# A change to a kernel

A Trainium2 kernel in raw Bass. Each change is traced through the code before it is run; then its result is given, and at the end why.

## The inputs

From the reference program:

~~~python
D_MODEL = 2048
BATCH = 1
SEQ = 512
DEPTH = 1
DEC_BATCH = 8
DEC_SEQ = 1
PAST_LEN = 2048
PAGE_SIZE = 128
D_POOL = D_MODEL // 2
POOL_WINDOWS = (2, 4, 8, 16)
N_POOL_GROUPS = len(POOL_WINDOWS)
POOL_GROUP = D_POOL // N_POOL_GROUPS
POOL_MAX = max(POOL_WINDOWS)
D_ATTN = D_MODEL - D_POOL
HEAD_DIM = 64
N_HEADS = D_ATTN // HEAD_DIM
DILATED_PATTERNS = ((128, 1), (512, 4), (2048, 16))
WIN_MAX = max(w for w, _ in DILATED_PATTERNS)
BAND_BLOCK = 128
D_IN = 2 * D_POOL + 4 * D_ATTN
RMS_EPS = 1e-6
kernel_name = 'hybrid_pool_dilated_swa_step'
_drawn_inputs = setup_inputs
def setup_inputs(seed: int = 0) -> dict:
    key = jax.random.key(seed)
    ks = jax.random.split(key, 12)
    l_win = min(WIN_MAX, PAST_LEN)
    f32 = jnp.float32
    return {
        'x_prompt': jax.random.normal(ks[0], (BATCH, SEQ, D_MODEL), f32),
        'x_sample': jax.random.normal(ks[1], (DEC_BATCH, DEC_SEQ, D_MODEL), f32),
        'state_pool': jax.random.normal(ks[2], (DEPTH, DEC_BATCH, POOL_MAX - 1, D_POOL), f32),
        'cache_k_win': jax.random.normal(ks[3], (DEPTH, DEC_BATCH, l_win, N_HEADS, HEAD_DIM), f32),
        'cache_v_win': jax.random.normal(ks[4], (DEPTH, DEC_BATCH, l_win, N_HEADS, HEAD_DIM), f32),
        'norm_g': 1.0 + 0.05 * jax.random.normal(ks[5], (DEPTH, D_MODEL), f32),
        'w_in': jax.random.normal(ks[6], (DEPTH, D_MODEL, D_IN), f32) * D_MODEL ** -0.5,
        'pool_w': jax.random.normal(ks[7], (DEPTH, N_POOL_GROUPS, POOL_GROUP, POOL_GROUP), f32) * POOL_GROUP ** -0.5,
        'pool_scale': 1.0 + 0.1 * jax.random.normal(ks[8], (DEPTH, D_POOL), f32),
        'w_out': jax.random.normal(ks[9], (DEPTH, D_POOL + D_ATTN, D_MODEL), f32) * (D_POOL + D_ATTN) ** -0.5,
        'final_norm_g': 1.0 + 0.05 * jax.random.normal(ks[10], (D_MODEL,), f32),
    }
def setup_inputs(seed=0):
    import zlib
    import numpy as np
    out = dict(_drawn_inputs(seed))
    spreads = {}
    factors = {}
    for name, (base, spread) in spreads.items():
        noise = np.random.default_rng([zlib.crc32(name.encode()), seed]).standard_normal(out[name].shape)
        drawn = base * np.exp(spread * noise) if base else spread * noise
        out[name] = __import__('jax').numpy.asarray(drawn.astype(out[name].dtype))
    for name, factor in factors.items():
        out[name] = (out[name] * factor).astype(out[name].dtype)
    return out
~~~

## The kernel

This version passes the check below. Parts that the changes do not touch are left out, as marked.

~~~python
from contextlib import ExitStack
import concourse.bass as bass
import numpy as np
from concourse import mybir
from concourse.alu_op_type import AluOpType as ALU
F32 = mybir.dt.float32
F32R = mybir.dt.float32r
ACT = mybir.ActivationFunctionType
AX_X = mybir.AxisListType.X
P = 128
D_MODEL = 2048
SEQ = 512
NB = 8
NT = SEQ + NB
HT = NT // 2
D_HALF = 1024
HEADS, E = 16, 64
PAIRS = HEADS // 2
# ... lines 19 to 22 left out
KT = D_MODEL // P
# ... lines 24 to 26 left out
NCH = 18
COL_OF = (2048, 3072, 4096, 0, 1024, 5120)
QT = SEQ // P
PARTS = P // NB
POS_T = (8, 6, 6)
POS = sum(POS_T) + 1
POS_AT = ((0, 8), (8, 14), (14, POS))
LW = 16 + SEQ + 16 * NB
ARENA = 15760
SCALE = float(E) ** -0.5
# ... lines 37 to 45 stand in the diff
class Plan:
    def __init__(self, qk, s, kn, ur, kq, ns, pt, vm, vr, av, pick, mix, gate):
        self.qk, self.s, self.kn, self.ur = qk, s, kn, ur
# ... lines 49 to 57 stand in the diff
    [0, 128, 512, 512, 16, POS * HEADS, 64, 4, NB]).tolist()
def constants():
# ... lines 60 to 78 left out
    sb = ds[:, :, None].astype(np.float32) * slopes + neg_log(cs)[:, :, None]
# ... lines 80 to 85 left out
def layer_step(nc, x_prompt, x_sample, state_pool, cache_k, cache_v, norm_g, w_in, pool_w,
               pool_scale, w_out, final_g, consts, y_prompt, y_sample, pool_state_p, k_win_p,
               v_win_p, pool_state_s, k_new, v_new):
    with ExitStack() as ctx:
        def sb(name, shape, dt=F32):
            return ctx.enter_context(nc.sbuf_tensor(name, shape, dt))
        def bank(name):
            return ctx.enter_context(nc.psum_tensor(name, [P, 512], F32))
        def sem(name):
            return ctx.enter_context(nc.semaphore(name))
# ... lines 96 to 112 left out
        pss_out = pool_state_s.rearrange("l b s c -> (l b) s c")
        pss_in = state_pool.rearrange("l b s c -> (l b) s c")
# ... lines 115 to 120 stand in the diff
        w_lo = sb("w_lo", [P, SLOTS, CK, P], F32R)
        q_hl = sb("q_hl", [P, SEQ], F32R)
        k_hh = sb("k_hh", [P, SEQ], F32R)
        k_ll = sb("k_ll", [P, SEQ], F32R)
        pt_hi = sb("pt_hi", [P, QT, SEQ], F32R)
        pt_lo = sb("pt_lo", [P, QT, SEQ], F32R)
# ... lines 127 to 132 stand in the diff
        tab = sb("tab", [P, C_END])
        rstd_bc = sb("rstd_bc", [P, NT])
        stat = sb("stat", [P, 40])
        pscale = sb("pscale", [P, PAIRS])
        small = sb("small", [P, 4 + 3 * NB])
        arena = sb("arena", [P, ARENA])
# ... lines 139 to 162 left out
        z_gp = [take(NT), take(NT)]
# ... lines 164 to 167 left out
        attn = take(NT)
        th = take(NT)
        vv = take(POS * P)
# ... lines 171 to 174 left out
        ns_s = take(2 * POS)
        p_s = take(2 * POS)
        av = take(P)
# ... lines 178 to 181 left out
        mix_in = [kk[:, NT * i:NT * i + NT] for i in range(5)] + [z_q]
        take = carver()
        take(POS * P + NT)
# ... lines 185 to 187 left out
        y_t = [mix_in[0], mix_in[1]]
        ss_y = mix_in[2][:, 0:5 * KT].rearrange("p (t d) -> p t d", t=5)
        sq_junk, sq_wide = mix_in[3][:, 0:P], mix_in[3][:, P:3 * P]
# ... lines 191 to 197 stand in the diff
        def after_split(i):
            return SPLIT_ORDER.index(i) + 1
        ss, ms, sd, rstd = stat[:, 0:5], stat[:, 5:10], stat[:, 10:15], stat[:, 15:20]
        nmax, den, rden = stat[:, 20:24], stat[:, 24:28], stat[:, 28:32]
        least, den_s = small[:, 0:2], small[:, 2:4]
# ... lines 203 to 226 left out
        w_used = sem("w_used")
# ... lines 228 to 230 left out
        qk_split = sem("qk_split")
        qk_rows_t, qk_rows_c = sem("qk_rows_t"), sem("qk_rows_c")
# ... lines 233 to 256 left out
        pool_mixed = sem("pool_mixed")
        k_in, v_in = sem("k_in"), sem("v_in")
        kq_prod, kq_sum = sem("kq_prod"), sem("kq_sum")
        ns_done, ex_s, stats_t, least_done = (
            sem("ns_done"), sem("ex_s"), sem("stats_t"), sem("least_done"))
        away_done, away_exp, combined = sem("away_done"), sem("away_exp"), sem("combined")
# ... lines 263 to 275 stand in the diff
        y_scaled = sem("y_scaled")
        half_done, half_out, half_turned = sem("half_done"), sem("half_out"), sem("half_turned")
# ... lines 278 to 282 left out
        IN_TILES = 6 * PAIRS
        IN_CHUNKS = NCH * PAIRS
        OUT_CHUNKS = 3 * KT
        def due(step):
            pr, j = divmod(step, NCH)
            if pr > PAIRS:
# ... lines 289 to 319 left out
        def _(sp):
# ... lines 321 to 346 left out
            def load_past(dst, rows, pr, t, done):
                lo = POS_AT[t][0]
                to = dst[:, P * lo:P * (lo + POS_T[t])].rearrange("p (s x) -> p s x", x=P)
                sp.dma_start(to, rows[t][:, :, P * pr:P * pr + P]).then_inc(done, 16)
            def load_keys(pr, t):
                if t == 0 and pr > 0:
                    sp.wait_ge(kq_sum, 3 * pr)
                load_past(kk, k_rows, pr, t, k_in)
            def load_values(pr, t):
                if t == 0 and pr > 0:
                    sp.wait_ge(av_done, pr)
                load_past(vv, v_rows, pr, t, v_in)
# ... lines 359 to 376 stand in the diff
                sp.dma_start(x_res[q][:, 0:SEQ].rearrange("p (t x) -> p t x", t=QT),
# ... lines 378 to 381 left out
            for step in range(IN_CHUNKS + OUT_CHUNKS):
                if step + 3 < IN_CHUNKS + OUT_CHUNKS:
                    load_chunk(step + 3)
                for pr, j, p in due(step):
                    if j == 8:
                        sp.dma_start(st_nat[0:NB * HIST, :],
                                     st[:, P * pr:P * pr + P]).then_inc(st_in, 16)
# ... lines 389 to 396 stand in the diff
                        sp.wait_ge(v_nat_c, pr + 1)
                        sp.dma_start(v_out[:, :, P * pr:P * pr + P],
                                     v_nat.rearrange("p (t x) -> p t x", t=QT)).then_inc(kv_st, 16)
                    if j == p.kn + 3:
# ... lines 401 to 403 left out
                n = step - IN_CHUNKS
# ... lines 405 to 420 stand in the diff
                if n >= 0:
# ... lines 422 to 427 left out
            for h in range(2):
                for i, part in enumerate((slice(0, D_HALF), slice(D_HALF, D_MODEL))):
# ... lines 430 to 433 left out
            sp.wait_ge(f_out_s, 1)
# ... lines 435 to 442 stand in the diff
            pe.wait_ge(id_in, 16)
# ... lines 444 to 458 left out
            def chunk(n):
# ... lines 460 to 464 left out
                else:
# ... lines 466 to 468 left out
                    elif c == 0 and t == 2:
                        pe.wait_ge(pool_mixed, PAIRS)
                        pe.wait_ge(o_done, 2 * PAIRS)
                    elif c == 0:
# ... lines 473 to 476 left out
                if n >= IN_CHUNKS and c == 2:
                    order = (13, 14, 11, 12, 15)
                for k in order:
# ... lines 480 to 486 stand in the diff
                            mm = pe.matmul(dst[h][:, 0:HT], w, m[:, k, HT * h:HT * h + HT],
# ... lines 488 to 497 left out
                mm.then_inc(w_used, 1)
            def half_chunk(d, c, h):
                n = IN_CHUNKS + OUT_N[d, c]
# ... lines 501 to 513 left out
            def score(pr, h, u):
                pe.wait_ge(qk_split, 2 * pr + h + 1)
                if u == 0 and h == 0 and pr >= 2 and pr % 2 == 0:
                    pe.wait_ge(pool_mixed, pr)
# ... lines 518 to 680 left out
        def _(act):
# ... lines 682 to 691 left out
            def square_x(t):
# ... lines 693 to 695 left out
                act.activation(junk_l[t % 2], x_nat[:, t, :], ACT.Square,
                               accum_out=ss_x[:, t, 0:1]).then_inc(sq_a, 1)
# ... lines 698 to 704 left out
            for k in range(KT):
                act.wait_ge(x_turned, k + 1)
                act.activation(mov_hi[:, k, 0:SEQ], x_banks[k % 4][:, :], ACT.Copy,
                               scale=g_t[:, k:k + 1]).then_inc(x_hi_done, 1)
                if k in (5, 10):
                    split_hi(k // 5)
            def qk_hi(pr, h):
                own, other = own_other(h)
# ... lines 713 to 717 left out
                act.activation(k_hh[other, :], z_k[own, 0:SEQ], ACT.Copy).then_inc(qk_hi_done, 1)
            def exps(pr, h, u):
                for i, at in UNITS[u]:
# ... lines 721 to 723 left out
                    act.activation(pb_, pb_, ACT.Exp, scale=-1.0, bias=nmax[:, i:i + 1],
                                   accum_out=den[:, i:i + 1]).then_inc(exped, 1)
# ... lines 726 to 741 left out
            def side(pr, h):
                own, other = own_other(h)
# ... lines 744 to 746 left out
                act.activation(o_side[own, :], ps_o[other, :], ACT.Copy).then_inc(side_done, 1)
            def early(pr, j, p):
# ... lines 749 to 756 left out
                    norm_unit(pr, 1, j - s1 - 2)
                if j == p.qk[0]:
# ... lines 759 to 773 stand in the diff
                        act.wait_ge(mean_done, 3 * pr)
                        act.wait_ge(u_rows_t, pr)
                    act.activation(
                        lev[0][:, 16 + SEQ:LW].rearrange("p (b s) -> p b s", b=NB)[:, :, 0:HIST],
                        ps_m[:, P:P + NB * HIST].rearrange("p (b s) -> p b s", b=NB),
                        ACT.Copy).then_inc(st_c, 1)
                    if pr > 0:
                        act.wait_ge(av_done, pr)
                    act.activation(vv[:, P * (POS - 1):P * POS], ps_m[:, 0:P],
                                   ACT.Copy).then_inc(v_rows_c, 1)
                if j == 7:
                    act.wait_ge(qk_rows_t, pr + 1)
# ... lines 786 to 788 left out
                    act.activation(kk[:, P * (POS - 1):P * POS], ps_m[:, P:2 * P],
                                   ACT.Copy).then_inc(qk_rows_c, 1)
                if j == 11:
                    act.wait_ge(v_nat_t, pr + 1)
                    act.activation(v_nat, ps_m[:, :], ACT.Copy).then_inc(v_nat_c, 1)
                if j == p.kn + 1:
                    act.wait_ge(k_nat_t, pr + 1)
                    act.activation(k_nat, ps_m[:, :], ACT.Copy).then_inc(k_nat_c, 1)
                if j == p.ur + 1:
                    act.wait_ge(u_rows_t, pr + 1)
                    if pr > 0:
                        act.wait_ge(us_st, 16 * pr)
                        act.wait_ge(up_st, 16 * pr)
                    act.activation(u_rows[0:NB, 1, :], ps_m[0:NB, P:2 * P], ACT.Copy)
                    act.activation(u_rows[0:HIST, 0, :], ps_m[0:HIST, 0:P],
                                   ACT.Copy).then_inc(u_rows_c, 1)
                if j == 17:
                    act.wait_ge(mean_done, 3 * pr + 3)
                    if pr >= 2:
# ... lines 808 to 813 stand in the diff
                    act.wait_ge(qk_rows_t, pr + 1)
                elif pr > 0:
                    act.wait_ge(st_t, pr)
                z = (z_q, z_k, z_v)[i]
                act.activation(z_rep[i % 2].rearrange("p (b a) -> p b a", b=NB),
                               z[:, SEQ:NT].unsqueeze(2).to_broadcast([P, NB, PARTS]),
                               ACT.Copy).then_inc(spread_done, 1)
            def late(pr, j, p):
# ... lines 822 to 827 stand in the diff
                    exps(pr, 1, j - s1 - 1)
# ... lines 829 to 832 left out
                if j == p.ns + 1:
                    act.wait_ge(away_done, pr + 1)
                    act.activation(away[0:2, :], away[0:2, :], ACT.Exp,
                                   scale=-1.0).then_inc(away_exp, 1)
                if j == 9 and pr % 2 == 1:
                    act.wait_ge(pw_in, 16 * (pr // 2) + 16)
                    act.activation(pw_hi[:, :, :], pw_raw, ACT.Copy).then_inc(pw_hi_done, 1)
                if j == 12:
# ... lines 841 to 843 left out
                    for h, at in ((0, 0), (1, 3 * E)):
                        a = act.activation(
                            v_hl[:, :, at:at + E],
                            v_nat.rearrange("p (t h e) -> p t h e", t=QT, h=2)[:, :, h],
                            ACT.Copy)
                    a.then_inc(v_hi_done, 1)
                if j == 16:
# ... lines 851 to 853 left out
                    act.activation(th, z_gp[pr % 2], ACT.Tanh).then_inc(gp_tanh, 1)
                if j == p.gate - 1:
                    act.wait_ge(tile_out, 6 * pr + 8)
                    act.wait_ge(gp_gate, pr + 1)
                    act.activation(th, z_ga, ACT.Tanh).then_inc(ga_tanh, 1)
# ... lines 859 to 865 stand in the diff
                    act.wait_ge(pool_mixed, PAIRS - 12 + i)
                c = 0 if i < 6 else (1 if i < 11 else 2)
                act.wait_ge(w_used, IN_CHUNKS - 1 + c)
                act.activation(mov_hi[:, i, :], branch_tile(i), ACT.Copy).then_inc(m_hi_done, 1)
            def y_out(d):
# ... lines 871 to 877 stand in the diff
                act.activation(y_t[q][:, 0:HT], lo[:, 0:HT], ACT.Copy)
                act.activation(y_t[q][:, HT:NT], hi[:, 0:HT], ACT.Copy).then_inc(yt_done, 1)
            def y_square(d):
                act.wait_ge(y_added, d + 1)
                for t in range(QT + 1):
                    n = P if t < QT else NB
                    cols = slice(P * d, P * d + P)
                    src = y[:, t, cols] if t < QT else y_s[0:NB, cols]
                    if not (d == 0 and t == 0):
                        act.wait_ge(y_sq, 5 * d + t)
                    act.activation(sq_junk[0:n, :], src, ACT.Square,
                                   accum_out=ss_y[0:n, t, d:d + 1]).then_inc(y_sq, 1)
            for step in range(IN_CHUNKS + OUT_CHUNKS):
# ... lines 891 to 893 left out
                if step == 5:
                    act.wait_ge(rs_turned, 1)
                    act.activation(rstd_bc[:, 0:SEQ], ps_s[:, :], ACT.Copy)
                    act.activation(rstd_bc[:, SEQ:NT], ps_m[:, 0:NB], ACT.Copy).then_inc(rstd_in, 1)
                for pr, j, p in due(step):
                    early(pr, j, p)
                if 0 < step < IN_CHUNKS + OUT_CHUNKS - 2:
                    split_hi(step + 2)
                if step == 1:
                    act.wait_ge(g_turned, 2)
                    act.activation(x_smp[0:NB, :], x_smp[0:NB, :], ACT.Square,
                                   accum_out=ss_x[0:NB, QT, 0:1]).then_inc(sq_p, 1)
# ... lines 906 to 912 left out
                for pr, j, p in due(step):
# ... lines 914 to 935 stand in the diff
                    act.activation(stat[:, 36:37], stat[:, 35:36], ACT.Sqrt)
# ... lines 937 to 939 left out
            def half_evict(d, h):
# ... lines 941 to 944 left out
                act.activation(y_t[q][:, HT * h:HT * h + HT], out_bank(d)[h][:, 0:HT],
                               ACT.Copy).then_inc(half_out, 1)
            def half_squares(h):
                cols = slice(P * (KT - 2), D_MODEL)
                act.wait_ge(half_added, 2 * h + 2)
                for i, t in enumerate((0,) if h == 0 else (2, QT)):
# ... lines 951 to 954 left out
                    src = y[:, t, cols] if t < QT else y_s[0:NB, cols]
                    act.activation(sq_wide[0:n, :], src, ACT.Square,
                                   accum_out=ss_y[0:n, t, KT - 2:KT - 1]).then_inc(half_sq, 1)
            for h in range(2):
# ... lines 959 to 967 left out
                for part in (slice(0, D_HALF), slice(D_HALF, D_MODEL)):
                    act.activation(y[:, t, part], y[:, t, part], ACT.Copy,
                                   scale=rstd[:, t:t + 1]).then_inc(f_out_a, 1)
        @block.gpsimd
        def _(pool):
# ... lines 973 to 981 left out
            pool.dma_start(pss_out[:, 0:HIST - 1, :], pss_in[:, 1:HIST, :]).then_inc(hist_st, 16)
            new_pos = slice(P * (POS - 1), P * POS)
            def send_k_row(pr):
                pool.wait_ge(qk_rows_c, pr + 1)
                pool.dma_start(kn_out[:, P * pr:P * pr + P], kk[0:P:PARTS, new_pos]).then_inc(kn_st, 16)
# ... lines 987 to 992 stand in the diff
                pool.dma_start(pss_out[:, HIST - 1, cols], u_rows[0:NB, 1, :]).then_inc(us_st, 16)
                pool.dma_start(psp_out[:, cols], u_rows[0:HIST, 0, :]).then_inc(up_st, 16)
            for pr in range(PAIRS):
                if pr > 0:
# ... lines 997 to 1008 stand in the diff
                own = slice(2 * h, 2 * h + 2)
# ... lines 1010 to 1020 left out
        def _(dve):
# ... lines 1022 to 1032 left out
            def split_lo(n):
# ... lines 1034 to 1037 left out
                dve.tensor_tensor(to_lo[:, 0:hi - lo, :], w_raw[:, n % SLOTS, 0:hi - lo, :],
                                  to_hi[:, 0:hi - lo, :].bitcast(F32),
                                  ALU.subtract).then_inc(w_lo_done, 1)
# ... lines 1041 to 1051 left out
            dve.tensor_tensor(mov_lo[:, :, SEQ:NT], xg, mov_hi[:, :, SEQ:NT].bitcast(F32),
                              ALU.subtract).then_inc(x_lo_done, 1)
# ... lines 1054 to 1071 left out
            def qk_lo(pr, h):
                own, other = own_other(h)
# ... lines 1074 to 1079 left out
                o.then_inc(qk_split, 1)
            def head_bias(pr, h):
# ... lines 1082 to 1085 left out
                dve.scalar_tensor_tensor(out=nbias, in0=tab[:, C_DIST:C_DIST + SEQ],
                                         scalar=tab[:, C_SLOPE + 2 * pr + h:C_SLOPE + 2 * pr + h + 1],
                                         in1=tab[:, C_NLOG:C_NLOG + SEQ], op0=ALU.mult,
                                         op1=ALU.add).then_inc(bias_done, 1)
            def bias_unit(pr, h, u):
# ... lines 1091 to 1095 left out
                for i, at in UNITS[u]:
                    n = P * (i + 1)
                    dve.tensor_tensor_reduce(out=pbuf[r % 2][:, at:at + n],
                                             in0=ps_s[:, at:at + n], in1=nbias[:, SEQ - n:SEQ],
                                             scale=1.0, scalar=3e38, op0=ALU.add, op1=ALU.min,
                                             accum_out=nmax[:, i:i + 1]).then_inc(biased, 1)
# ... lines 1102 to 1105 left out
            def p_lo(pr, h, u):
                dve.wait_ge(pt_hi_done, 6 * pr + 3 * h + u + 1)
                for i, at in UNITS[u]:
                    blk = (slice(None), slice(0, i + 1), slice(P * i, P * i + P))
                    o = dve.tensor_tensor(pt_lo[blk],
                                          ps_t[:, at:at + P * (i + 1)].rearrange(
                                              "p (j x) -> p j x", j=i + 1),
                                          pt_hi[blk].bitcast(F32), ALU.subtract)
                o.then_inc(pt_split, 1)
# ... lines 1115 to 1121 stand in the diff
            def keys(pr, t):
                lo, hi = POS_AT[t]
# ... lines 1124 to 1132 left out
                dve.tensor_reduce(sc_s[:, 2 * lo:2 * hi], k.rearrange("p (x e) -> p x e", e=E),
                                  AX_X, ALU.add).then_inc(kq_sum, 1)
            def sample_bias(pr):
# ... lines 1136 to 1139 left out
                for h in range(2):
                    o = dve.tensor_tensor_reduce(out=ns_s[:, h::2], in0=sc_s[:, h::2],
                                                 in1=sbt[:, :, 2 * pr + h], scale=1.0, scalar=3e38,
                                                 op0=ALU.add, op1=ALU.min,
                                                 accum_out=least[:, h:h + 1])
                o.then_inc(ns_done, 1)
            def values(pr, t):
                lo, hi = POS_AT[t]
                dve.wait_ge(v_in, 48 * pr + 48)
                dve.wait_ge(ex_s, pr + 1)
                if t == 2:
                    dve.wait_ge(v_rows_c, pr + 1)
                    dve.wait_ge(vn_st, 16 * pr + 16)
                n = 2 * (hi - lo)
# ... lines 1154 to 1165 stand in the diff
                return a.unsqueeze(2).to_broadcast([2, NB, PARTS])
            def part_least(pr):
                mins = by_seq(ps_m[0:2, 0:P])
                dve.wait_ge(stats_t, pr + 1)
                dve.tensor_reduce(least_all, mins, AX_X, ALU.min).then_inc(least_done, 1)
                dve.wait_ge(least_done, pr + 1)
                dve.tensor_tensor(by_seq(away[0:2, :]), mins, spread(least_all),
                                  ALU.subtract).then_inc(away_done, 1)
            def part_share(pr):
# ... lines 1175 to 1181 left out
                dve.tensor_reduce(total, by_seq(share[0:2, :]), AX_X, ALU.add).then_inc(combined, 1)
# ... lines 1183 to 1185 left out
                dve.tensor_tensor(by_seq(share[0:2, :]), by_seq(away[0:2, :]), spread(r_total),
                                  ALU.mult).then_inc(share_done, 1)
# ... lines 1188 to 1193 left out
                                  ps_m[:, 0:2].unsqueeze(2).to_broadcast([P, 2, NB]),
                                  ALU.mult).then_inc(own_done, 1)
# ... lines 1196 to 1203 stand in the diff
                                          ALU.mult)
                o.then_inc(mixed, 1)
            def level(pr, i):
                src = lev[0] if i == 0 else lev[1 + (i - 1) % 2]
# ... lines 1208 to 1217 left out
                dve.tensor_tensor(dst[:, 16:LW], src[:, 16:LW], src[:, 16 - s:LW - s],
                                  ALU.add).then_inc(lev_done, 1)
            def mix_pool(g, dt):
# ... lines 1221 to 1229 left out
                o.then_inc(pool_mixed, 1)
            def early(pr, j, p):
# ... lines 1232 to 1243 left out
                if j == 12:
                    if pr > 0:
                        dve.wait_ge(u_rows_t, pr)
                    take_tile(n + 11, 1, [
                        (lev[0][:, 16:16 + HT], 0, 0, HT),
# ... lines 1249 to 1256 stand in the diff
                        dve.wait_ge(mixed, pr)
                    take_tile(n + 17, 1, whole(z_ga), 0.5)
                if pr % 2 == 1 and j - 1 in p.mix:
                    mix_pool(pr // 2, p.mix.index(j - 1))
                if j == p.pick:
# ... lines 1262 to 1274 left out
                if j == p.ns + 1:
                    part_least(pr)
                if j == p.pt:
# ... lines 1278 to 1285 stand in the diff
                    qk_lo(pr, 1)
# ... lines 1287 to 1292 left out
                if j == 12:
                    dve.wait_ge(v_hi_done, pr + 1)
                    vn = v_nat.rearrange("p (t x) -> p t x", t=QT)
                    for h in range(2):
                        vh = v_hl[:, :, 3 * E * h:3 * E * h + E].bitcast(F32)
                        o = dve.tensor_tensor(v_hl[:, :, E * (1 + h):E * (2 + h)],
                                              vn[:, :, E * h:E * h + E], vh, ALU.subtract)
# ... lines 1300 to 1302 left out
                for t in range(3):
                    if j == p.kq[t]:
                        keys(pr, t)
                if j == p.kq[2]:
                    sample_bias(pr)
# ... lines 1308 to 1315 stand in the diff
                                      ALU.subtract).then_inc(pw_split, 1)
                g = pr // 2
# ... lines 1318 to 1321 left out
                if j == 16:
# ... lines 1323 to 1332 left out
                    dve.scalar_tensor_tensor(out=pooled[:, SEQ:NT], in0=total[:, samp],
                                             scalar=iw, in1=lev[0][:, samp], op0=ALU.mult,
                                             op1=ALU.subtract).then_inc(mean_done, 1)
                    dve.wait_ge(mean_done, 3 * pr + 2)
                    dve.tensor_tensor(pooled[:, 0:16], t16, lev[0][:, 16:32],
                                      ALU.subtract).then_inc(mean_done, 1)
                if j == 17:
                    dve.wait_ge(pooled_hi_done, pr + 1)
                    dve.tensor_tensor(pooled_lo[:, pr % 2, :], pooled_at(pr),
                                      pooled_hi[:, pr % 2, :].bitcast(F32),
                                      ALU.subtract).then_inc(pooled_split, 1)
                    dve.wait_ge(gp_tanh, pr + 1)
                    dve.scalar_tensor_tensor(out=z_gp[pr % 2], in0=th, scalar=1.0, in1=z_gp[pr % 2],
                                             op0=ALU.add, op1=ALU.mult).then_inc(gp_gate, 1)
# ... lines 1347 to 1355 left out
            def branch_lo(i):
                dve.wait_ge(m_hi_done, after_split(i))
                dve.tensor_tensor(mov_lo[:, i, :], branch_tile(i), mov_hi[:, i, :].bitcast(F32),
                                  ALU.subtract).then_inc(m_split, 1)
            def add_res(d):
                q = d % 3
                if d == 0:
                    for s in (kn_st, vn_st, us_st, up_st):
                        dve.wait_ge(s, 16 * PAIRS)
# ... lines 1365 to 1369 left out
                dve.tensor_tensor(y_s[0:NB, cols], ps_m[0:NB, 0:P],
                                  x_res[q][0:NB, SEQ:SEQ + P], ALU.add).then_inc(y_added, 1)
# ... lines 1372 to 1378 left out
            for step in range(IN_CHUNKS + OUT_CHUNKS):
# ... lines 1380 to 1386 left out
                if step == 2:
                    dve.wait_ge(sq_pm, QT)
                    dve.tensor_reduce(ss_x[:, 3, 0:1], junk_p, AX_X, ALU.add).then_inc(ss_done, 1)
                if step == 3:
                    dve.wait_ge(sq_a, 3)
                    dve.wait_ge(ss_done, 1)
                    dve.tensor_reduce(ss, ss_x, AX_X, ALU.add).then_inc(ss_done, 1)
                    dve.wait_ge(ss_done, 2)
                    dve.tensor_scalar(ms, ss, 1.0 / D_MODEL, EPS, ALU.mult, ALU.add).then_inc(ms_done, 1)
# ... lines 1396 to 1400 left out
                for pr, j, p in due(step):
# ... lines 1402 to 1427 stand in the diff
                        scale_y(d)
            def half_add(d, h):
# ... lines 1430 to 1435 left out
                o = dve.tensor_tensor(
# ... lines 1437 to 1439 left out
                    ALU.add)
# ... lines 1441 to 1444 left out
            def half_square(h):
                src = y[:, 2 * h + 1, P * (KT - 2):D_MODEL]
                dve.wait_ge(half_added, 2 * h + 2)
                dve.tensor_tensor_reduce(out=sq_wide_v, in0=src, in1=src, scale=1.0, scalar=0.0,
                                         op0=ALU.mult, op1=ALU.add,
                                         accum_out=ss_y[:, 2 * h + 1, KT - 2:KT - 1]
# ... lines 1451 to 1465 left out
            for h in range(2):
# ... lines 1467 to 1472 left out
                dve.tensor_reduce(ss[:, own], ss_y[:, own, :], AX_X, ALU.add).then_inc(f_sum, 1)
# ... lines 1474 to 1488 left out
def kernel(**inputs):
# ... lines 1490 to 1493 left out
    for name in INS:
        a = np.ascontiguousarray(inputs[name])
        arrays[f"in_{name}"] = a
        args.append(nc.dram_tensor(f"in_{name}", a.shape, mybir.dt.from_np(a.dtype),
                                   kind="ExternalInput").ap())
# ... lines 1499 to 1505 left out
~~~

## The check

Each version is built for the chip and then run in the instruction-level simulator with its race detector on. The run must end, and the outputs must be finite and agree with the reference within bounds. A version can fail by a data race, a semaphore race, a deadlock, NaN or inf, wrong values, a read of memory that it has not written, or a refusal by the build. The simulator fills memory that was never written with NaN and refuses most reads of bytes that still belong to an earlier tile.

## Change 1, to the kernel above

~~~diff
--- before.py
+++ after.py
@@ -37,9 +37,9 @@
 EPS = 1e-6
 MASKED = 1e30
 OUT_K = (0, 1, 2, 3, 4, 5, 8, 9, 10, 11, 12, 6, 7, 13, 14, 15)
-SPLIT_ORDER = (0, 1, 2, 3, 4, 5, 6, 7, 8, 9, 10, 13, 14, 11, 12, 15)
-RELOADED = (0, 1, 2, 3, 4, 5, 6, 7, 8, 9, 10, 13, 14)
-MIX_BUFS = 6
+SPLIT_ORDER = (0, 1, 2, 11, 12, 15)
+RELOADED = (0, 1, 2)
+STAGED = (8, 9, 10, 3, 11, 12, 4, 5, 13, 14)
 OUT_SEQ = tuple((d, c) for c in range(3) for d in range(3)) + tuple(
     (d, c) for d in range(3, KT) for c in range(3))
 OUT_N = {dc: n for n, dc in enumerate(OUT_SEQ)}
@@ -49,9 +49,9 @@
         self.kq, self.ns, self.pt, self.vm, self.vr, self.av = kq, ns, pt, vm, vr, av
         self.pick, self.mix, self.gate = pick, mix, gate
 USUAL = Plan(qk=(7, 12), s=(8, 13), kn=13, ur=15, kq=(17, 18, 19), ns=20, pt=22,
-             vm=(20, 21, 21), vr=22, av=24, pick=25, mix=(19, 21), gate=20)
-FINAL = Plan(qk=(7, 11), s=(8, 12), kn=13, ur=14, kq=(9, 10, 11), ns=15, pt=17,
-             vm=(12, 13, 14), vr=15, av=18, pick=20, mix=(17, 18), gate=19)
+             vm=(20, 21, 21), vr=(22, 23), av=24, pick=25, mix=(19, 21), gate=20)
+FINAL = Plan(qk=(7, 11), s=(8, 12), kn=13, ur=14, kq=(8, 9, 10), ns=17, pt=19,
+             vm=(13, 14, 14), vr=(18, 20), av=20, pick=21, mix=(17, 18), gate=19)
 PLANS = (USUAL,) * (PAIRS - 1) + (FINAL,)
 UNITS = (((0, 0), (1, 128)), ((2, 0),), ((3, 0),))
 C_ID, C_DIST, C_NLOG, C_SLOPE, C_SB, C_INV, C_IW, C_OWN, C_END = np.cumsum(
@@ -115,6 +115,8 @@
         yp = y_prompt.rearrange("b (t p) d -> (b p) t d", p=P)
         ys_out = y_sample.rearrange("b s d -> (b s) d")
         mix_dram = nc.dram_tensor("mix_scratch", [KT, P, NT], F32, kind="Internal").ap()
+        hi_dram = nc.dram_tensor("hi_scratch", [KT, P, NT], F32, kind="Internal").ap()
+        lo_dram = nc.dram_tensor("lo_scratch", [KT, P, NT], F32, kind="Internal").ap()
         mov_hi = sb("mov_hi", [P, KT, NT], F32R)
         mov_lo = sb("mov_lo", [P, KT, NT], F32R)
         w_hi = sb("w_hi", [P, SLOTS, CK, P], F32R)
@@ -127,6 +129,8 @@
         v_hl = sb("v_hl", [P, QT, 4 * E], F32R)
         pooled_hi = sb("pooled_hi", [P, 2, NT], F32R)
         pooled_lo = sb("pooled_lo", [P, 2, NT], F32R)
+        stg_hi = sb("stg_hi", [P, NT], F32R)
+        stg_lo = sb("stg_lo", [P, NT], F32R)
         pw_hi = sb("pw_hi", [P, 2, 256], F32R)
         pw_lo = sb("pw_lo", [P, 2, 256], F32R)
         w_raw = sb("w_raw", [P, SLOTS, CK, P])
@@ -191,7 +195,7 @@
         sq_wide_v = mix_in[4][:, 0:2 * P]
         def branch_tile(i):
             if i in RELOADED:
-                return mix_in[RELOADED.index(i) % MIX_BUFS]
+                return mix_in[RELOADED.index(i)]
             return {11: z_gp[0], 12: z_gp[1], 15: attn}[i]
         def pooled_at(pr):
             return lev[2 - pr // 2 % 2][:, 16:16 + NT]
@@ -263,13 +267,16 @@
         share_done, share_t, own_done = sem("share_done"), sem("share_t"), sem("own_done")
         spread_done = sem("spread_done")
         pv_s = sem("pv_s")
+        av_add = sem("av_add")
         av_done = sem("av_done")
         av_sum = sem("av_sum")
         attn_gated, mixed = sem("attn_gated"), sem("mixed")
-        mix_st, pmix_st = sem("mix_st"), sem("pmix_st")
+        pmix_st = sem("pmix_st")
+        stg_hi_done, stg_split, stg_st = sem("stg_hi_done"), sem("stg_split"), sem("stg_st")
+        mov_in = {i: sem(f"mov_in{i}") for i, k in enumerate(OUT_K) if k in STAGED}
         kn_st, vn_st, us_st, up_st = sem("kn_st"), sem("vn_st"), sem("us_st"), sem("up_st")
         kv_st, hist_st = sem("kv_st"), sem("hist_st")
-        mix_back = [sem(f"mix_back{i}") for i in range(MIX_BUFS)]
+        mix_back = [sem(f"mix_back{i}") for i in range(len(RELOADED))]
         m_hi_done, m_split = sem("m_hi_done"), sem("m_split")
         yt_done, y_turned, y_added, y_sq = sem("yt_done"), sem("y_turned"), sem("y_added"), sem("y_sq")
         xr_in = [sem(f"xr_in{i}") for i in range(3)]
@@ -359,18 +366,17 @@
             def reload(i):
                 k = OUT_K[i]
                 r = RELOADED.index(i)
-                if k < PAIRS:
-                    sp.wait_ge(pmix_st, 16 * (k // 2 * 2 + 2))
-                else:
-                    sp.wait_ge(mix_st, 16 * (k - PAIRS + 1))
                 if r == 0:
+                    sp.wait_ge(pmix_st, 16 * len(RELOADED))
                     sp.wait_ge(kq_sum, 3 * PAIRS)
-                if r == 5:
-                    sp.wait_ge(qk_rows_t, PAIRS)
-                    sp.wait_ge(qk_split, 2 * PAIRS)
-                if r >= MIX_BUFS:
-                    sp.wait_ge(m_split, after_split(RELOADED[r - MIX_BUFS]))
-                sp.dma_start(mix_in[r % MIX_BUFS], mix_dram[k]).then_inc(mix_back[r % MIX_BUFS], 16)
+                sp.dma_start(mix_in[r], mix_dram[k]).then_inc(mix_back[r], 16)
+            def load_split(i):
+                k = OUT_K[i]
+                c = 0 if i < 6 else (1 if i < 11 else 2)
+                sp.wait_ge(stg_st, 32 * len(STAGED))
+                sp.wait_ge(w_used, IN_CHUNKS - 1 + c)
+                sp.dma_start(mov_hi[:, i, :].bitcast(F32), hi_dram[k]).then_inc(mov_in[i], 16)
+                sp.dma_start(mov_lo[:, i, :].bitcast(F32), lo_dram[k]).then_inc(mov_in[i], 16)
             def load_res(d):
                 q = d % 3
                 cols = slice(P * d, P * d + P)
@@ -389,8 +395,8 @@
                         if pr % 2 == 1:
                             sp.dma_start(pw_raw, pw[pr // 2:pr // 2 + 1].rearrange(
                                 "a p c d -> (a p) c d")).then_inc(pw_in, 16)
-                    if j in (6, 7, 8):
-                        load_keys(pr, j - 6)
+                    if j in (5, 6, 7):
+                        load_keys(pr, j - 5)
                     if j in (10, 11, 12):
                         load_values(pr, j - 10)
                     if j == 14:
@@ -405,16 +411,10 @@
                 if n == -4:
                     for r in range(3):
                         reload(RELOADED[r])
-                if n == -3:
-                    reload(RELOADED[3])
-                if n == -2:
-                    reload(RELOADED[4])
-                    reload(RELOADED[5])
-                if n in (0, 1, 2, 3):
-                    for r in range(6, len(RELOADED))[2 * n:2 * n + 2]:
-                        reload(RELOADED[r])
+                for i in {-1: (3, 4, 5), 0: (6, 7, 8), 1: (9, 10), 2: (13, 14)}.get(n, ()):
+                    load_split(i)
                 if n == 7:
-                    sp.wait_ge(m_split, KT)
+                    sp.wait_ge(m_split, len(SPLIT_ORDER))
                     sp.wait_ge(kv_st, 32 * PAIRS)
                     for e in range(3):
                         load_res(e)
@@ -435,8 +435,8 @@
             sp.dma_start(ys_out, y_s[0:NB, :]).then_inc(f_st, 16)
             sp.wait_ge(f_st, 16 * (2 * QT + 1))
             for s, n in ((kv_st, 2 * PAIRS), (kn_st, PAIRS), (vn_st, PAIRS),
-                         (us_st, PAIRS), (up_st, PAIRS), (hist_st, 1), (mix_st, PAIRS - 1),
-                         (pmix_st, PAIRS - 2)):
+                         (us_st, PAIRS), (up_st, PAIRS), (hist_st, 1),
+                         (pmix_st, len(RELOADED)), (stg_st, 2 * len(STAGED))):
                 sp.wait_ge(s, 16 * n)
         @block.tensor
         def _(pe):
@@ -480,7 +480,10 @@
                     if n < 3:
                         pe.wait_ge(x_lo_done, k + 2)
                     if n >= IN_CHUNKS and t < 3:
-                        pe.wait_ge(m_split, after_split(k))
+                        if k in mov_in:
+                            pe.wait_ge(mov_in[k], 32)
+                        else:
+                            pe.wait_ge(m_split, after_split(k))
                     whi, wlo = (w[:, k - lo, :] for w in w_at(n))
                     for i, (w, m) in enumerate(((whi, mov_hi), (whi, mov_lo), (wlo, mov_hi))):
                         for h in range(2):
@@ -759,15 +762,6 @@
                     qk_hi(pr, 0)
                 if j == p.qk[1]:
                     qk_hi(pr, 1)
-                if j == p.kq[2] + 1:
-                    act.wait_ge(ns_done, pr + 1)
-                    if pr > 0:
-                        act.wait_ge(pv_s, 3 * pr)
-                        act.wait_ge(share_done, pr)
-                    for h in range(2):
-                        a = act.activation(p_s[:, h::2], ns_s[:, h::2], ACT.Exp, scale=-1.0,
-                                           bias=least[:, h:h + 1], accum_out=den_s[:, h:h + 1])
-                    a.then_inc(ex_s, 1)
                 if j == 13:
                     act.wait_ge(st_t, pr + 1)
                     if pr > 0:
@@ -808,6 +802,11 @@
                         act.wait_ge(tile_done, pr // 2 * 2)
                     act.activation(pooled_hi[:, pr % 2, :], pooled_at(pr),
                                    ACT.Copy).then_inc(pooled_hi_done, 1)
+            def stage_hi(k, src):
+                e = STAGED.index(k)
+                if e > 0:
+                    act.wait_ge(stg_st, 32 * e)
+                act.activation(stg_hi[:, :], src, ACT.Copy).then_inc(stg_hi_done, 1)
             def each_part(pr, i):
                 act.wait_ge(tile_out, 6 * pr + 3 + i)
                 if i == 2:
@@ -822,6 +821,23 @@
                 s0, s1 = p.s
                 if j in (5, 6, 10):
                     each_part(pr, (5, 6, 10).index(j))
+                if j == p.pick + 1 and pr < PAIRS - 1:
+                    act.wait_ge(mixed, pr + 1)
+                    stage_hi(PAIRS + pr, attn)
+                if pr % 2 == 1 and j - 2 in p.mix:
+                    dt = p.mix.index(j - 2)
+                    if pr - 1 + dt in STAGED:
+                        act.wait_ge(pool_mixed, pr + dt)
+                        stage_hi(pr - 1 + dt, z_gp[dt])
+                if j == p.kq[2] + 1:
+                    act.wait_ge(ns_done, pr + 1)
+                    if pr > 0:
+                        act.wait_ge(pv_s, 3 * pr)
+                        act.wait_ge(share_done, pr)
+                    for h in range(2):
+                        a = act.activation(p_s[:, h::2], ns_s[:, h::2], ACT.Exp, scale=-1.0,
+                                           bias=least[:, h:h + 1], accum_out=den_s[:, h:h + 1])
+                    a.then_inc(ex_s, 1)
                 if s0 + 1 <= j < s0 + 4:
                     exps(pr, 0, j - s0 - 1)
                 if s1 + 1 <= j < s1 + 4:
@@ -859,7 +875,7 @@
             def branch_hi(i):
                 if i in RELOADED:
                     r = RELOADED.index(i)
-                    act.wait_ge(mix_back[r % MIX_BUFS], 16 * (r // MIX_BUFS + 1))
+                    act.wait_ge(mix_back[r], 16)
                 elif i == 15:
                     act.wait_ge(mixed, PAIRS)
                 else:
@@ -871,7 +887,7 @@
                 q = d % 2
                 act.wait_ge(w_used, last_chunk(d) + 2)
                 if d == 0:
-                    act.wait_ge(m_split, KT)
+                    act.wait_ge(m_split, len(SPLIT_ORDER))
                 if d >= 2:
                     act.wait_ge(y_turned, d - 1)
                 lo, hi = out_bank(d)
@@ -914,22 +930,12 @@
                     late(pr, j, p)
                 n = step - IN_CHUNKS
                 if n == -2:
-                    for i in range(0, 3):
+                    for i in (0, 1):
                         branch_hi(i)
                 if n == -1:
-                    for i in range(3, 6):
-                        branch_hi(i)
-                if n == 0:
-                    for i in (6, 7):
-                        branch_hi(i)
-                if n == 1:
-                    for i in (8, 9):
-                        branch_hi(i)
-                if n == 2:
-                    for i in (10, 13):
-                        branch_hi(i)
+                    branch_hi(2)
                 if n == 3:
-                    for i in (14, 11, 12):
+                    for i in (11, 12):
                         branch_hi(i)
                 if n == 4:
                     branch_hi(15)
@@ -987,6 +993,10 @@
             def send_v_row(pr):
                 pool.wait_ge(v_rows_c, pr + 1)
                 pool.dma_start(vn_out[:, P * pr:P * pr + P], vv[0:P:PARTS, new_pos]).then_inc(vn_st, 16)
+            def send_split(k):
+                pool.wait_ge(stg_split, STAGED.index(k) + 1)
+                pool.dma_start(hi_dram[k], stg_hi[:, :].bitcast(F32)).then_inc(stg_st, 16)
+                pool.dma_start(lo_dram[k], stg_lo[:, :].bitcast(F32)).then_inc(stg_st, 16)
             def send_u(pr):
                 pool.wait_ge(u_rows_c, pr + 1)
                 cols = slice(P * pr, P * pr + P)
@@ -997,12 +1007,14 @@
                     g = pr // 2 - 1
                     if pr % 2 == 0:
                         for dt in range(2):
+                            if 2 * g + dt in STAGED:
+                                send_split(2 * g + dt)
+                                continue
                             pool.wait_ge(pool_mixed, 2 * g + dt + 1)
                             pool.dma_start(mix_dram[2 * g + dt], z_gp[dt]).then_inc(pmix_st, 16)
                 send_k_row(pr)
                 if pr > 0:
-                    pool.wait_ge(mixed, pr)
-                    pool.dma_start(mix_dram[pr - 1 + PAIRS], attn).then_inc(mix_st, 16)
+                    send_split(pr - 1 + PAIRS)
                 send_v_row(pr)
                 send_u(pr)
             for h in range(2):
@@ -1115,7 +1127,7 @@
             def head_out(pr, h):
                 own, other = own_other(h)
                 if h == 0 and pr > 0:
-                    dve.wait_ge(mix_st, 16 * pr)
+                    dve.wait_ge(stg_split, STAGED.index(PAIRS + pr - 1) + 1)
                 dve.wait_ge(side_done, 2 * pr + h + 1)
                 dve.tensor_tensor(attn[own, 0:SEQ], ps_o[own, :], o_side[own, :],
                                   ALU.add).then_inc(o_done, 1)
@@ -1154,12 +1166,26 @@
                 vt = vv[:, P * lo:P * hi].rearrange("p (x e) -> p x e", e=E)
                 dve.tensor_tensor(vt, vt, p_s[:, 2 * lo:2 * hi].unsqueeze(2).to_broadcast([P, n, E]),
                                   ALU.mult).then_inc(pv_s, 1)
-            def value_sum(pr):
-                dve.wait_ge(pv_s, 3 * pr + 3)
+            def add_positions(pr, i, to, n, other):
+                out = av if to is None else vv[:, P * to:P * (to + n)]
+                to = to or 0
+                if i > 0:
+                    dve.wait_ge(av_add, 5 * pr + i)
+                o = dve.tensor_tensor(out, vv[:, P * to:P * (to + n)], vv[:, P * other:P * (other + n)],
+                                      ALU.add)
+                o.then_inc(av_add if i < 5 else av_done, 1)
+            def value_sum(pr, half):
+                if half == 0:
+                    dve.wait_ge(pv_s, 3 * pr + 3)
+                    add_positions(pr, 0, 0, 10, 10)
+                    return
+                add_positions(pr, 1, 0, 5, 5)
+                add_positions(pr, 2, 0, 2, 2)
+                add_positions(pr, 3, 0, 1, 1)
+                add_positions(pr, 4, 0, 1, 4)
                 if pr > 0:
                     dve.wait_ge(av_sum, pr)
-                dve.tensor_reduce(av, vv.rearrange("p (s x) -> p x s", x=P), AX_X,
-                                  ALU.add).then_inc(av_done, 1)
+                add_positions(pr, 5, None, 1, POS - 1)
             def by_seq(a):
                 return a.rearrange("p (b t) -> p b t", t=PARTS)
             def spread(a):
@@ -1196,8 +1222,6 @@
             def pick_heads(pr):
                 dve.wait_ge(av_sum, pr + 1)
                 dve.wait_ge(ga_gate, pr + 1)
-                if pr > 0:
-                    dve.wait_ge(mix_st, 16 * pr)
                 for h in range(2):
                     own = slice(E * h, E * h + E)
                     o = dve.tensor_tensor(attn[own, SEQ:NT], av_bank(pr)[own, NB * h:NB * h + NB], z_ga[own, SEQ:NT],
@@ -1249,8 +1273,10 @@
                         (lev[0][:, 16 + HT:16 + SEQ], 1, 0, SEQ - HT),
                         (lev[0][:, samp], 1, SEQ - HT, HT)])
                 if j == 15:
-                    if pr >= 2:
-                        dve.wait_ge(pmix_st, 32 * (pr // 2))
+                    if pr >= 2 and pr - 2 in STAGED:
+                        dve.wait_ge(stg_split, STAGED.index(pr - 2) + 1)
+                    elif pr >= 2:
+                        dve.wait_ge(pmix_st, 16 * min(pr // 2 * 2, len(RELOADED)))
                     take_tile(n + 14, 0, whole(z_gp[pr % 2]), 0.5)
                 if j == 18:
                     if pr > 0:
@@ -1278,8 +1304,18 @@
                     part_share(pr)
                 if j == p.pt + 1:
                     part_own(pr)
+            def stage_lo(k, src):
+                dve.wait_ge(stg_hi_done, STAGED.index(k) + 1)
+                dve.tensor_tensor(stg_lo[:, :], src, stg_hi[:, :].bitcast(F32),
+                                  ALU.subtract).then_inc(stg_split, 1)
             def late(pr, j, p):
                 s0, s1 = p.s
+                if j == p.pick + 1 and pr < PAIRS - 1:
+                    stage_lo(PAIRS + pr, attn)
+                if pr % 2 == 1 and j - 2 in p.mix:
+                    dt = p.mix.index(j - 2)
+                    if pr - 1 + dt in STAGED:
+                        stage_lo(pr - 1 + dt, z_gp[dt])
                 if j == p.qk[0]:
                     qk_lo(pr, 0)
                 if j == p.qk[1]:
@@ -1308,8 +1344,8 @@
                 for t in range(3):
                     if j == p.vm[t]:
                         values(pr, t)
-                if j == p.vr:
-                    value_sum(pr)
+                if j in p.vr:
+                    value_sum(pr, p.vr.index(j))
                 if j == 10 and pr % 2 == 1:
                     dve.wait_ge(pw_hi_done, pr // 2 + 1)
                     dve.tensor_tensor(pw_lo[:, :, :], pw_raw, pw_hi[:, :, :].bitcast(F32),
@@ -1402,26 +1438,16 @@
                     late(pr, j, p)
                 n = step - IN_CHUNKS
                 if n == -2:
-                    for i in range(0, 3):
+                    for i in (0, 1):
                         branch_lo(i)
                 if n == -1:
-                    for i in range(3, 6):
-                        branch_lo(i)
-                if n == 0:
-                    for i in (6, 7):
-                        branch_lo(i)
-                if n == 1:
-                    for i in (8, 9):
-                        branch_lo(i)
-                if n == 2:
-                    for i in (10, 13):
-                        branch_lo(i)
+                    branch_lo(2)
                 if n == 3:
-                    for i in (14, 11, 12):
+                    for i in (11, 12):
                         branch_lo(i)
                 if n == 4:
                     branch_lo(15)
-                    dve.wait_ge(m_split, KT)
+                    dve.wait_ge(m_split, len(SPLIT_ORDER))
                     dve.memset(ss_y, 0.0).then_inc(cleared, 1)
                 for d in range(KT - 2):
                     if step == last_chunk(d) + 3:
~~~

### Trace

1. The diff, in order.
- Constants: `SPLIT_ORDER` shrinks to 6, `RELOADED` to (0,1,2), `STAGED` holds ten k values; `MIX_BUFS` goes.
- Plans: `vr` becomes a pair; FINAL moves kq, ns, pt, vm, av, pick.
- New `hi_dram`, `lo_dram`, `stg_hi`, `stg_lo`; `branch_tile` loses its modulus.
- Semaphores `av_add`, `stg_hi_done`, `stg_split`, `stg_st`, ten `mov_in`; `mix_st` goes; three `mix_back`.
- SP: `reload` simplified, `load_split` new, keys loaded one step earlier, final waits altered.
- PE waits on `mov_in[k]` or `m_split`.
- ACT: the sample exp moves from `early` to `late`; `stage_hi` new; branch lists shrink.
- Pool: `send_split` replaces the attn store and some z_gp stores.
- DVE: `stage_lo`, tree `value_sum`, altered waits in `head_out`, `pick_heads` and the j == 15 tile.

2. Index maps. `OUT_K` places k=3,4,5 at i=3,4,5, k=8..12 at i=6..10 and k=13,14 at i=13,14. Those ten i are the `mov_in` keys, and the SP lists (3,4,5), (6,7,8), (9,10), (13,14) load each once. The remaining i are 0,1,2,11,12,15, exactly `SPLIT_ORDER`. Every contraction slice has one producer.

3. Does execution follow `STAGED`? Step is 18·pr + j. Attn stages at j=26: steps 26, 44, 62, 80, 98, 116, 134 for k=8..14. Pool tiles stage at j=21 and 23 of odd pr: pr=3 gives k=2 (not staged) and k=3 at 77; pr=5 gives k=4 at 111 and k=5 at 113; pr=7 gives 6 and 7, not staged. The sequence is 8,9,10,3,11,12,4,5,13,14, equal to `STAGED`. Pool issues 8; 9; 10; 3,11; 12; 4,5,13; 14 for pr=1..7, the same order.

4. The single staging pair. `stage_hi` for e waits `stg_st` at 32·e, the full sum of both DMAs of all earlier entries: 0, 32, ..., 288. `stage_lo` waits `stg_hi_done` at e+1; `send_split` waits `stg_split` at e+1. Could two DMAs on one semaphore let a wait pass early? The Trainium skill's DMA page warns of that when a later DMA's increments fill an earlier count; here entry e+1 is not issued until the sum is complete, and the total needs both. `stg_lo`'s overwrite is ordered through the same wait.

5. Can Pool's queue block this? Before split 3 (step 77) stand `send_u(3)`, whose rows come at step 70, and the store of tile 2, whose `pool_mixed` 3 comes at step 74. Before 11 stands `send_k_row(4)`, step 79. Before 4 stands `send_u(5)`, step 106. Before 13 stands k_row 6, step 115; before 14, k_row 7, step 133. Each predecessor is due before the stage that needs it, and `send_v_row(7)`, after split 14, feeds `values(7, 2)` only at step 140.

6. Attn reuse. `head_out(pr,0)` waits `stg_split` for k = 8+pr-1, incremented by DVE at j=8 of pair pr. Is that ahead of `head_out` in DVE's program? Its call is left out, but scores start at s=8, so the output follows. `stg_split` implies both ACT and DVE have read attn, and `pick_heads`, later on DVE, inherits it; its removed `mix_st` wait protected the same bytes.

7. z_gp reuse at j=15. pr=2 and 3 need `pmix_st` 32 (k=0,1); pr=4 needs 48 (k=2, step 74, store issued before step 87); pr=5,6,7 take `stg_split` for k=3,4,5, that is 4, 7, 8. `stage_hi` waits `pool_mixed` at pr+dt, which is k+1. The right bank of z_gp is read each time.

8. `value_sum` on 21 positions: 0–9 += 10–19; 0–4 += 5–9; 0–1 += 2–3; 0 += 1; 0 += 4; av = 0 + 20. Every position counts once. `to or 0` keeps `out=av` only for None. Back-to-back DVE dependence is a hazard on the VectorE page of the Trainium skill; `av_add` at 5·pr + i stands between each pair, with five increments per pair. `load_values` and the new row still wait `av_done`, now raised by the last add.

9. The exp moved to `late`. For usual pairs it falls at j=20, where `values` of the same step waits `ex_s` in DVE's `late`. Its own inputs, `ns_done` and the previous pair's `pv_s` and `share_done`, come from earlier steps. PE's wait around ns lies in left-out lines; ACT's only added predecessors are its own `early` and `split_hi`, work for earlier-freed slots. No printed edge makes a cycle.

10. FINAL plan. Key loads at steps 131–133 wait `kq_sum` 21, reached at 127; keys run at 134–136, exp at 137, values at 139–140, sums at 144 and 146, pick at 147. PE's av at j=20 needs `av_done` from DVE `late` at 146, where DVE needs `part_own` (early 146) and pair 6's `av_sum`. `branch_hi(15)` at 148 waits `mixed` 8. PSUM guards for the moved ns and av are left out; previously av was written at 144 and read at 146, already alongside output chunks.

11. Reload and load_split. Reload waits `pmix_st` 48 and `kq_sum` 24, then writes three tiles inside kk; the z_q waits are no longer needed. `load_split` waits `stg_st` 320, then `w_used` 143, 144 or 145. Chunk 141 reads slices 0–5, 142 reads 6–10, 143 reads 11–15, so every wait covers the last input reader. For i=13 the 145 needs input chunk 143 and no output chunk; SP has already issued later chunks. PE waits 32, both DMAs.

12. Operand legality. DMA ends are F32 on both sides through `bitcast(F32)`, so no cast arises on SP's HWDGE queue. Whether the builder wants an F32R producer for DMA-filled `mov_hi` the Trainium skill does not say; the bits were written as F32R before the round trip. New SBUF is 2·520·4 = 4160 bytes per partition; the total cannot be formed with `SLOTS` left out.

13. Late users. y_t, ss_y and x_res wait `m_split` 6, which includes slices 11, 12 and 15 and hence `mixed` 8. The staged sources were read earlier still, and SP's closing waits count 48 for `pmix_st` and 320 for `stg_st`.

14. Weighing: no printed line yields a fault. The riskiest access is the DMA into `mov_hi`/`mov_lo` under PE's reads; `sp.wait_ge(w_used, IN_CHUNKS - 1 + c)` and `pe.wait_ge(mov_in[k], 32)` close both sides. Residual doubt lies in left-out PSUM guards, space and builder checks. The forecast is a pass.

Verdict before the run: it passes the check (chance of passing: 75 in 100).

### Result

The version passed the check. It also gave the right result on a Trainium2 chip.

## Why change 1 passed

A near version failed with a semaphore race:

~~~text
SemaphoreRace: DVE (I-11017) waits for semaphore $194 pmix_st >= 16, which can be met by Pool (I-10325) (incremented it to 16) and also by Pool (I-10327) (incremented it to 32): on hardware the wait may pass after either.
~~~

From that version to this one:

~~~diff
--- before.py
+++ after.py
@@ -1277,5 +1277,5 @@
                         dve.wait_ge(stg_split, STAGED.index(pr - 2) + 1)
                     elif pr >= 2:
-                        dve.wait_ge(pmix_st, 16 * (pr - 1))
+                        dve.wait_ge(pmix_st, 16 * min(pr // 2 * 2, len(RELOADED)))
                     take_tile(n + 14, 0, whole(z_gp[pr % 2]), 0.5)
                 if j == 18:
~~~

The near version broke at DVE's reuse of `z_gp[pr % 2]` at `j == 15`. Pool sends tiles 0 and 1 back to back, each with `.then_inc(pmix_st, 16)`, and nothing makes it wait for the first store before it issues the second. Either store can therefore bring the count to 16.

The near version waited `16 * (pr - 1)`, which is 16 at pr=2. The message says that this value can be met by the Pool increment to 16 and also by the one to 32, so tile 1's store could release DVE while tile 0's still reads `z_gp[0]`. The printed line gives 32, 32 and 48 for pr=2, 3 and 4. The other form gives 16, 32 and 48, so only the first trip differs.

At 32 both stores are needed. A third cannot supply the count: it waits `pool_mixed` 3, which DVE raises at step 74, after its own waits at steps 51 and 69. The value 48 is the sum of all three stores. From pr=5 the wait is on `stg_split`.

The rule comes from the message, and the Trainium skill's DMA page agrees: an intermediate count on a semaphore shared by DMAs in flight does not tell which has landed. The kernel before the change used `32 * (pr // 2)`, the sum of whole pairs.

The trace in hindsight. The forecast was right. Step 7 decided it: it has the values 32, 32, 48 and ties each to the tiles it frees. It did not ask which store could meet each value. Step 4 put that question to `stg_st` alone, and step 14 named the `mov_hi`/`mov_lo` loads as the riskiest access, where the near version broke at `pmix_st`. The pass settles for the build and simulator the doubts over PSUM guards, space and DMA-filled `F32R` tiles; the right result on the chip covers that run. Steps 9 and 10 leaned on left-out lines for the guards around ns and av.

To carry over. When a change makes a wait on a semaphore that several DMAs increment finer than the batch issued together, list which stores can be in flight at each awaited value, and accept the value only if every store that it does not count is ordered after the wait or after the stores that it counts.
